# A change to a kernel

A Trainium2 kernel in raw Bass. Each change is traced through the code before it is run; then its result is given, and at the end why.

## The inputs

From the reference program:

~~~python
D_MODEL = 1024
BATCH = 1
SEQ = 256
DEPTH = 2
N_EVEN = (DEPTH + 1) // 2
N_ODD = DEPTH // 2
D_A = D_MODEL // 2
A_CONV = 3
D_B = D_MODEL // 2
POOL_WINDOWS = (2, 4, 8, 16)
POOL_GROUPS = len(POOL_WINDOWS)
POOL_GC = D_B // POOL_GROUPS
EV_IN = 3 * D_A + D_B
EV_MIX = D_A + D_B
D_C = D_MODEL // 2
HEAD_DIM = 64
H_C = D_C // HEAD_DIM
Q_BLOCK = 128
D_D = D_MODEL // 2
D_CONV = 31
OD_IN = 3 * D_C + H_C + 2 * D_D
OD_MIX = D_C + D_D
D_FF = int(math.ceil((8 * D_MODEL / 3) / 256) * 256)
ALPHA = (2.0 * DEPTH) ** 0.25
BETA = (8.0 * DEPTH) ** -0.25
LN_EPS = 1e-5
ATTN_HEADS = 8
ATTN_WIDTH = ATTN_HEADS * HEAD_DIM
GLA_HEADS = 4
GLA_DK = 64
GLA_DV = 128
GLA_K_WIDTH = GLA_HEADS * GLA_DK
GLA_V_WIDTH = GLA_HEADS * GLA_DV
GLA_GATE_RANK = 16
GLA_TAU = 16.0
GLA_CHUNK = 64
MIX_WIDTH = ATTN_WIDTH + GLA_V_WIDTH
IN_WIDTH = 3 * ATTN_WIDTH + 2 * GLA_K_WIDTH + 2 * GLA_V_WIDTH + GLA_GATE_RANK
D_FF_2 = -(-8 * D_MODEL // (3 * 256)) * 256
ROPE_THETA = 500000.0
def setup_inputs(seed=0):
    out = dict(first_inputs(seed))
    for name, value in second_inputs(seed + 1).items():
        if name != "x":
            out[name + "_2"] = value
    return out
def setup_inputs(seed=0):
    import zlib
    import numpy as np
    out = dict(_drawn_inputs(seed))
    spreads = {}
    factors = {'od_cn_b': 3.993}
    for name, (base, spread) in spreads.items():
        noise = np.random.default_rng([zlib.crc32(name.encode()), seed]).standard_normal(out[name].shape)
        drawn = base * np.exp(spread * noise) if base else spread * noise
        out[name] = __import__('jax').numpy.asarray(drawn.astype(out[name].dtype))
    for name, factor in factors.items():
        out[name] = (out[name] * factor).astype(out[name].dtype)
    return out
~~~

## The kernel

This version passes the check below. Parts that the changes do not touch are left out, as marked.

~~~python
from contextlib import ExitStack
import concourse.bass as bass
from concourse import mybir
ALU = mybir.AluOpType
ACT = mybir.ActivationFunctionType
AX_X = mybir.AxisListType.X
F32 = mybir.dt.float32
F32R = mybir.dt.float32r
I32 = mybir.dt.int32
P = 128
D = 1024
SEQ = 256
NT = SEQ // P
KD = D // P
CH = 512
D_FF = 2816
FC = 256
NC = D_FF // FC
KF = D_FF // P
HALF = D // 2
DEPTH = 2
ALPHA = (2.0 * DEPTH) ** 0.25
# ... lines 23 to 27 left out
MASKED = -1e30
# ... lines 29 to 41 left out
LAYERS = ("even", "odd", "hyb", "hyb")
# ... lines 43 to 52 left out
C_IDENT = 0
# ... lines 54 to 62 left out
R_EVCONV, R_PSCALE, R_DW, R_DWB, R_CNG, R_CNB, R_GLAB = 0, 3, 4, 35, 36, 37, 38
N_ROWS = 39
PROW = 16 * 7
PARAMS = 16 * 9
# ... lines 67 to 72 stand in the diff
    i = np.arange(P)
    c[:, C_IDENT:C_IDENT + P] = np.eye(P)
    c[:, C_ONE] = 1.0
    c[:, C_CAUSAL:C_CAUSAL + P] = np.where(i[:, None] >= i[None, :], 0.0, -MASKED)
# ... lines 77 to 105 left out
        self.sem, self.per, self.layers = sem, per, layers
    def at(self, layer, i):
        return self.layers.index(layer) * self.per + i + 1
class Chain:
    def __init__(self, eng, sem):
        self.eng, self.sem, self.n = eng, sem, 0
    def step(self, ins):
        self.n += 1
        ins.then_inc(self.sem, 1)
# ... lines 115 to 117 left out
class Unit:
    def __init__(self, u, j=0):
        self.slot = u % N_W
        self.loads = u // N_W + j + 1
        self.n = u + N_W * j
        self.fresh = u < N_W
def blocks_kernel(nc, a, out):
    ctx = ExitStack()
    with ctx:
        top = [1280]
        def place(name, shape, dt, at=None):
            size = 4
            for n in shape[1:]:
                size *= n
            if at is None:
                at = top[0]
                top[0] += (size + 31) // 32 * 32
            return nc.alloc_sbuf_tensor_at(name, list(shape), dt, offset=at), at
        w_hi, _ = place("w_hi", [P, N_W, 2 * CH], F32R)
        w_lo, at_wl = place("w_lo", [P, N_W, 2 * CH], F32R)
        raw, _ = place("raw", [P, N_W, 2 * CH], F32, at_wl)
        x, _ = place("x", [P, NT, D], F32)
        a_hi, at_a = place("a_hi", [P, KD, SEQ], F32R)
        a_lo, _ = place("a_lo", [P, KD, SEQ], F32R)
        h_hi, at_h = place("h_hi", [P, KF, SEQ], F32R)
        h_lo, at_hl = place("h_lo", [P, KF, SEQ], F32R)
        rows, at_rows = place("rows", [P, 3, D], F32)
        nbuf, _ = place("nbuf", [P, D], F32)
        const, _ = place("const", [P, N_CONST], F32)
        pcol, _ = place("pcol", [P, 4, N_ROWS], F32)
        w_up, _ = place("w_up", [2 * RANK, 2, SEQ], F32)
        tiny_hi, _ = place("tiny_hi", [P, KD, GATES], F32R)
        tiny_lo, _ = place("tiny_lo", [P, KD, GATES], F32R)
        low_w, _ = place("low_w", [P, KD, 2, 2, RANK], F32R)
        fbias, _ = place("fbias", [GATES, 1], F32)
        quads, _ = place("quads", [P, 2, QUADS, 4], F32)
# ... lines 154 to 159 stand in the diff
        squares, _ = place("squares", [P, D], F32, at_s)
        Y_LO = KF - KD
        at_m = at_h + KD * SEQ * 4
# ... lines 163 to 166 left out
        p_qk = scratch("p_qk", [P, NT, D], 0)
        qT, _ = place("qT", [P, 4, SEQ], F32, at_hl + Y_LO * SEQ * 4)
        kT, _ = place("kT", [P, 4, SEQ], F32, at_h)
        p_v = scratch("p_v", [P, NT, CH], 2)
        y_tok = scratch("y_tok", [P, NT, CH], 6)
        N_PROBS = 4
        probs = late("probs", [P, N_PROBS, 3 * P], 0)
        probsT = late("probsT", [P, 2, 3 * P], 6144)
        o_bias, _ = place("o_bias", [P, HEADS, 3 * P], F32, at_rows + 4 * D)
# ... lines 176 to 186 left out
        e_u, _ = place("e_u", [P, 4, PAD + SEQ], F32, at_h)
        e_sA, _ = place("e_sA", [P, 4, PAD + SEQ], F32, at_hl + Y_LO * SEQ * 4)
        e_edge, _ = place("e_edge", [P, 4, PAD], F32, at_hl + (Y_LO + 5) * SEQ * 4)
# ... lines 190 to 204 left out
        o_f, _ = place("o_f", [GATES, 4, SEQ], F32, at_s)
# ... lines 206 to 210 left out
        g_z, _ = place("g_z", [P, 2, SEQ], F32, at_s)
        g_e, _ = place("g_e", [P, 2, SEQ], F32, at_s + 2048)
        g_b, _ = place("g_b", [P, 2, SEQ], F32, at_s + 4096)
        g_lowT, _ = place("g_lowT", [2 * RANK, SEQ], F32, at_s + 6400)
        g_x = scratch("g_x", [P, 2, 2, SEQ], 6)
        g_att, _ = place("g_att", [P, 2 * GLA_H, P], F32, at_h + 4 * SEQ * 4)
        g_far, _ = place("g_far", [P, GLA_H, P], F32, at_hl + (Y_LO + 4) * SEQ * 4)
        ident = const[:, C_IDENT:C_IDENT + P]
# ... lines 219 to 235 left out
        ps = ctx.enter_context(nc.psum_tensor("ps", [P, 8, CH], F32))
        acc, tb = ps[:, 0:4, :], ps[:, 4:8, :]
        IN_BANK = ((0, 2), (1, 3))
        FFN_BANK = ((0, 2), (6, 7), (1, 3))
        FFN_BUF = (0, 1, 0)
        NA = [len(c) for c in COLS]
        U_A, U_B, U_C, U_D, u = [], [], [], [], 0
# ... lines 243 to 254 left out
        def glu_at(l, c, t):
            if isinstance(c, int) and c < 2:
                return 2 * NC * l + 2 * t + c + 1
            return c * 2 + (2 * NC * l + t + 1)
# ... lines 259 to 261 left out
        def sem(name):
            return ctx.enter_context(nc.semaphore(name))
# ... lines 264 to 276 left out
        silu_done, glu_done = sem("silu_done"), sem("glu_done")
        h_turned, h_high, h_low = stage("h_turned", NC), stage("h_high", NC), stage("h_low", NC)
# ... lines 279 to 295 left out
        o_fsum, o_fbiased, o_fcum = (stage(n, 1, [1]) for n in ("o_fsum", "o_fbiased", "o_fcum"))
        o_soft = stage("o_soft", 1, [1])
        cum_kept, cum_spread = sem("cum_kept"), sem("cum_spread")
# ... lines 299 to 304 stand in the diff
        qk_turned, q_out, k_out = stage("qk_turned", 4, attn), stage("q_out", 2, attn), stage("k_out", 2, attn)
        logits, lows, weighed = stage("logits", HEADS, attn), stage("lows", HEADS, attn), stage("weighed", HEADS, attn)
        p_turned, attended = stage("p_turned", HEADS, attn), stage("attended", HEADS, attn)
# ... lines 308 to 322 left out
        def w_ffn(l):
            if l < 2:
                both = a["ffn_w_in"][l].rearrange("(k p) (h c n) -> h p k c n", p=P, h=2, n=FC)
                return both[0], both[1]
            return tuple(a[n][l - 2].rearrange("(k p) (c n) -> p k c n", p=P, n=FC) for n in ("w_gate_2", "w_up_2"))
        def w_down(l):
            return a["ffn_w_out"][l] if l < 2 else a["w_down_2"][l - 2]
# ... lines 330 to 346 left out
        def pre_row(k):
            return rows[:, 2 if is_ln[k] else 1, :]
        def heads(ap, n):
# ... lines 350 to 355 stand in the diff
            else:
                last = {"A": U_A[l] + 3, "B": U_B[l] + KD - 1, "C": U_C[l] + 3, "D": U_D[l] + KF - 1}[phase]
                eng.wait_ge(w_used, c * 4 + (last + 1) if phase in "AC" else last + 1)
# ... lines 359 to 384 left out
        def _(sp):
            def load(v, left, right, split, whole=True, between=None):
                if not v.fresh:
                    sp.wait_ge(w_used, v.n - N_W + 1)
                dst = raw[:, v.slot, :].rearrange("p (i h n) -> p i h n", i=2, h=2) if split else raw[:, v.slot, :]
                sp.dma_start(dst[:, :, 0, :] if split else dst[:, 0:CH], left).then_inc(raw_in[v.slot] if whole else left_in[v.slot], 16)
                if between:
                    between()
                sp.dma_start(dst[:, :, 1, :] if split else dst[:, CH:2 * CH], right).then_inc(raw_in[v.slot], 16)
            def ffn_chunk(l, c, j, unit0):
                gate, up = w_ffn(l)
# ... lines 396 to 401 stand in the diff
            sp.dma_start(ident, a["shape_consts"][:, C_IDENT:C_IDENT + P]).then_inc(const_in, 16)
            load_x(0, 0)
            for l in every:
                win = w_in(l).rearrange("(k p) n -> k p n", p=P)
                for c, col in enumerate(COLS[l]):
                    for q in range(4):
                        load(Unit(U_A[l] + 4 * c + q), win[2 * q, :, col:col + CH], win[2 * q + 1, :, col:col + CH], False,
# ... lines 409 to 412 left out
                        if (l, c, q) == (0, 0, 3):
                            for row, src in prow_rows:
                                sp.dma_start(prow[row:row + src.shape[0], :], src).then_inc(prow_in, 16)
# ... lines 416 to 429 stand in the diff
                    sp.wait_ge(x_ready.sem, x_ready.at(NB - 1, 2 * t + h))
                    sp.dma_start(out[0, P * t:P * (t + 1), half], x[:, t, half]).then_inc(out_done, 16)
            sp.wait_ge(out_done, 16 * 2 * NT)
        @block.tensor
        def _(pe):
            def three_passes(bank, hi, lo, v, part, first, last):
                wh, wl = w_hi[:, v.slot, part], w_lo[:, v.slot, part]
                nc.tensor.matmul(ps[:, bank, :], hi, wh, start=first, stop=False)
                nc.tensor.matmul(ps[:, bank, :], hi, wl, start=False, stop=False)
                return nc.tensor.matmul(ps[:, bank, :], lo, wh, start=False, stop=last)
# ... lines 440 to 446 left out
            def rows_unit(v, hi, lo, first, last, tiles, halves=(0, 1)):
                pe.wait_ge(w_low, v.n + 1)
                for t in tiles:
                    tok = slice(P * t, P * (t + 1))
                    for h in halves:
                        mm = three_passes(2 * t + h, hi[:, tok], lo[:, tok], v, slice(CH * h, CH * (h + 1)), first, last)
                return mm
            def joint_chunk(units, c, banks, free_bank, hook):
                for t in range(NT):
                    free_bank(c, t)
                for q, v in enumerate(units):
                    pe.wait_ge(w_low, v.n + 1)
                    mm = in_unit(v, q, banks[0], 0)
                    if q == 3:
                        mm.then_inc(acc_done, 1)
                    in_unit(v, q, banks[1], 1).then_inc(w_used, 1)
                    hook(c, q)
# ... lines 464 to 472 left out
            def first_passes():
                hi, lo, wh, wl = a_hi[:, 0, 0:P], a_lo[:, 0, 0:P], w_hi[:, 0, 0:CH], w_lo[:, 0, 0:CH]
# ... lines 475 to 509 left out
            def first_chunks(l, phase, u0, banks, free_bank, hook):
                kk = 2 * l + (phase == "C")
                for t in range(NT):
                    for c in range(2):
                        free_bank(c, t)
                        for q in range(4):
                            if c == 0 and q % 2 == 0:
                                pe.wait_ge(x_low.sem, x_low.at(kk, 2 * t + q // 2))
                            if t == 0 and c == 1 and q == (2 if kk == 1 else 3):
                                turn_x(kk, 1)
                            v = Unit(u0 + 4 * c + q)
                            pe.wait_ge(w_low, v.n + 1)
                            mm = in_unit(v, q, banks[c][t], t)
                            if t == 1:
                                mm.then_inc(w_used, 1)
                            elif q == 3:
                                mm.then_inc(acc_done, 1)
                            if t == 1:
                                hook(c, q)
            def out_units(l, units, t, halves=(0, 1)):
                for i in units:
# ... lines 531 to 533 left out
                    mm = rows_unit(Unit(U_B[l] + i), h_hi[:, k, :], h_lo[:, Y_LO + k, :], i == 0, i == KD - 1, (t,), halves)
                    if t == 1:
                        mm.then_inc(w_used, 1)
                    elif i == KD - 1:
                        mm.then_inc(acc_done, 1)
            def down(l):
# ... lines 540 to 547 stand in the diff
                final = l + 1 == len(LAYERS)
                for t in range(NT - final):
                    for k in range(joint, KF):
                        if t == 0 and k % 2 == 0:
                            pe.wait_ge(h_low.sem, h_low.at(l, k // 2))
                        if t == 1 and k == joint + turn_after(2 * l + 1) and l + 1 < len(LAYERS):
                            turn_x(2 * l + 2, 0)
                        mm = rows_unit(Unit(U_D[l] + k), h_hi[:, k, :], h_lo[:, k, :], False, k == KF - 1, (t,))
                        if t == 1:
                            mm.then_inc(w_used, 1)
                        elif k == KF - 1:
                            mm.then_inc(acc_done, 1)
                if final:
                    for h in range(2):
                        for k in range(joint, KF):
                            mm = rows_unit(Unit(U_D[l] + k), h_hi[:, k, :], h_lo[:, k, :], False, k == KF - 1, (1,), (h,))
# ... lines 564 to 567 left out
            def turn_half(t, h):
                pe.wait_ge(const_in, 16)
                pe.wait_ge(x_in[t][h], 16)
                for b in range(4):
                    tr = nc.tensor.transpose(tb[:, 2 * h + t, P * b:P * (b + 1)], x[:, t, CH * h + P * b:CH * h + P * (b + 1)], ident)
                tr.then_inc(x_turned.sem, 1)
            def turn_x(kk, t):
                src = nbuf[:, :] if pre[kk - 1] else x[:, t, :]
                for h in range(2):
                    pe.wait_ge(x_ready.sem, x_ready.at(kk - 1, 2 * t + h))
                    for b in range(4):
                        tr = nc.tensor.transpose(tb[:, h, P * b:P * (b + 1)],
                                                 src[:, CH * h + P * b:CH * h + P * (b + 1)], ident)
                    tr.then_inc(x_turned.sem, 1)
            def turn_blocks(bank, src, col, st):
                for b in range(2):
                    for t in range(NT):
                        tr = nc.tensor.transpose(tb[:, bank, SEQ * b + P * t:SEQ * b + P * (t + 1)],
                                                 src[:, t, col + P * b:col + P * (b + 1)], ident)
                tr.then_inc(st.sem, 1)
            def turn_tile(bank, src, st):
                for b in range(4):
                    tr = nc.tensor.transpose(ps[:, bank, P * b:P * (b + 1)], src[:, P * b:P * (b + 1)], ident)
                tr.then_inc(st.sem, 1)
# ... lines 592 to 609 left out
            def even_hook(c, q):
                if (c, q) == (1, 3):
                    pe.wait_ge(prow_in, PROW)
                    for b in range(4):
                        tr = nc.tensor.transpose(tb[:, 3, N_ROWS * b:N_ROWS * (b + 1)], prow[:, P * b:P * (b + 1)],
                                                 ident[0:N_ROWS, 0:N_ROWS])
                    tr.then_inc(params_turned, 1)
# ... lines 617 to 692 left out
            def turn_conv(t):
                for b in range(4):
                    tr = nc.tensor.transpose(tb[:, 2 + t, P * b:P * (b + 1)], o_acc[b][:, P * t:P * (t + 1)], ident)
# ... lines 696 to 788 left out
            def head_turn(l, h):
# ... lines 790 to 792 left out
                for i in range(3):
                    tr = nc.tensor.transpose(tb[:, 2 + h % 2, P * i:P * (i + 1)], probs[:, h % N_PROBS, P * i:P * (i + 1)], ident)
                tr.then_inc(p_turned.sem, 1)
# ... lines 796 to 815 left out
            def turn_quads(bank, i):
                for g in range(4):
                    for t in range(NT):
                        tr = nc.tensor.transpose(tb[:, bank + g // 2, SEQ * (g % 2) + P * t:SEQ * (g % 2) + P * (t + 1)],
                                                 o_rep[i][:, t, g, :, :].rearrange("p j c -> p (j c)"), ident)
                tr.then_inc(o_turned.sem, 1)
# ... lines 822 to 880 left out
                turn_y(l, g_normed, 0, (1,))
            def turn_y(l, ready, first, tiles=range(NT)):
                src = g_o if ready is g_normed else o_tok if LAYERS[l] == "odd" else y_tok
# ... lines 884 to 898 stand in the diff
                    if c >= 2:
                        pe.wait_ge(a_out, out_at(l, c - 2, t))
                    elif l > 0:
# ... lines 902 to 904 left out
                else:
                    first_chunks(l, "A", U_A[l], IN_BANK, free_in, hook)
                for c in range(1 if l == 0 else 2, NA[l]):
                    joint_chunk([Unit(U_A[l] + 4 * c + q) for q in range(4)], c, IN_BANK[c % 2], free_in, hook)
                if LAYERS[l] == "even":
                    even_rest()
                elif LAYERS[l] == "odd":
                    odd_rest()
                else:
                    hyb_rest(l)
                def free_ffn(c, t):
                    if isinstance(c, int):
# ... lines 917 to 929 stand in the diff
            chain = Chain(act, act_step)
            fed = [0]
            def half_high(u, i):
                act.wait_ge(raw_in[u] if i else left_in[u], 16)
                cols = slice(CH * i, CH * (i + 1))
                nc.scalar.activation(w_hi[:, u, cols], raw[:, u, cols], ACT.Copy).then_inc(w_high if i else left_high, 1)
            def first_split(t, h):
                act.wait_ge(x_turned.sem, 2 * h + t + 1)
                nc.scalar.activation(a_hi[:, 4 * h:4 * h + 4, P * t:P * (t + 1)],
                                     tb[:, 2 * h + t, :].rearrange("p (b n) -> p b n", b=4), ACT.Copy).then_inc(x_high.sem, 1)
            def high(v):
# ... lines 941 to 943 left out
                nc.scalar.activation(w_hi[:, v.slot, :], raw[:, v.slot, :], ACT.Copy).then_inc(w_high, 1)
            def feed(n):
                for u in range(fed[0], min(n, U_END)):
                    high(Unit(u))
                fed[0] = max(fed[0], min(n, U_END))
            def x_split(kk, t):
                for h in range(2):
                    act.wait_ge(x_turned.sem, x_turned.at(kk, 2 * t + h))
                    nc.scalar.activation(a_hi[:, 4 * h:4 * h + 4, P * t:P * (t + 1)],
                                         tb[:, h, :].rearrange("p (b n) -> p b n", b=4), ACT.Copy).then_inc(x_high.sem, 1)
            def load_rows(k):
# ... lines 955 to 958 left out
                for slot, col, row in norm_rows(k):
                    if (k, slot) != (2, 1):
                        act.dma_start(rows[:, slot, col:col + row.shape[0]], row.partition_broadcast(P)).then_inc(rows_in, 16)
            def boundary(k, t):
                l, ffn = divmod(k, 2)
                def settle(before):
                    if pre[k]:
                        act.wait_ge(spread2.sem, spread2.at(k, before))
                    elif not is_ln[k]:
                        act.wait_ge(squared.sem, squared.at(k, before))
# ... lines 969 to 974 left out
                        tile_done(act, t, l, "D" if ffn else "B")
# ... lines 976 to 978 left out
                        tile_done(act, t, l, "D")
# ... lines 980 to 999 left out
            def chunk_out(l, c, t):
                tile_done(act, t, l, "A", c)
                bank, f = acc[:, IN_BANK[c % 2][t], :], ACT.Copy
                if l == 0:
                    dst = (e_pc, e_pv, e_pu, e_pb)[c][:, t, :]
                elif l == 1:
                    dst = (o_d1[:, t, :], o_d2[:, t, :], p_qk[:, t, 0:CH], p_qk[:, t, CH:D], p_v[:, t, :])[c]
                    f = ACT.Sigmoid if c == 1 else f
                else:
                    dst = (g_pqk[:, t, :], p_qk[:, t, 0:CH], p_qk[:, t, CH:D], g_v[:, t, :], g_r[:, t, :], p_v[:, t, :])[c]
                    f = ACT.Silu if c == 4 else f
                nc.scalar.activation(dst, bank, f).then_inc(a_out, 1)
            def blocks(bank):
                return tb[:, bank, :].rearrange("p (b n) -> p b n", b=2)
            def even_step(c):
                if c == 1:
                    act.wait_ge(params_turned, 1)
                    nc.scalar.activation(pcol[:, :, :], tb[:, 3, 0:4 * N_ROWS].rearrange("p (b r) -> p b r", b=4),
                                         ACT.Copy).then_inc(params_out, 1)
                    act.wait_ge(e_turned.sem, e_turned.at(0, 1))
                    for i in range(2):
                        nc.scalar.activation(e_cT[:, 2 * i:2 * i + 2, :], blocks(i), ACT.Copy).then_inc(e_act.sem, 1)
# ... lines 1022 to 1068 left out
            def odd_rest():
# ... lines 1070 to 1078 left out
                for t in range(NT):
                    act.wait_ge(y_turned.sem, y_turned.at(1, 2 + t))
                    for b in range(4):
                        ins = nc.scalar.activation(o_y[:, t, b, :], tb[:, t, P * b:P * (b + 1)], ACT.Silu,
# ... lines 1083 to 1090 left out
            def hyb_step(l, c, end):
                if c == 0:
# ... lines 1093 to 1096 left out
                    for b in range(2):
                        col = 2 * (l - 2) + b
                        ins = nc.scalar.activation(g_z[:, b, :], tb[:, 2, SEQ * b:SEQ * (b + 1)], ACT.Identity,
# ... lines 1100 to 1130 left out
            def linear_squares(l, t):
                act.wait_ge(g_done.sem, g_done.at(l, t))
                for h in range(GLA_H):
                    ins = nc.scalar.activation(nbuf[:, CH * t + P * h:CH * t + P * (h + 1)],
                                               acc[:, 1 + 2 * t, GLA_DV * h:GLA_DV * (h + 1)], ACT.Square,
                                               accum_out=g_ssq[:, t, h:h + 1])
                ins.then_inc(g_spread.sem, 1)
            def q_part(l):
                for i in range(2):
                    act.wait_ge(qk_turned.sem, qk_turned.at(l, i))
                    nc.scalar.activation(qT[:, 2 * i:2 * i + 2, :], blocks(2 + i), ACT.Copy, scale=-SCALE).then_inc(q_out.sem, 1)
            def spread_quads(i, bank):
                act.wait_ge(o_turned.sem, o_turned.at(1, 1 + i))
                turned = tb[:, bank:bank + 2, :].rearrange("p k (b n) -> p (k b) n", b=2)
                for j in range(4):
                    rows_j, n = slice(32 * j, 32 * (j + 1)), min(SEQ, XW - PADT + j)
                    nc.scalar.activation(o_x[i][rows_j, :, PADT - j:PADT - j + n], turned[rows_j, :, 0:n],
                                         ACT.Copy).then_inc(o_quad.sem, 1)
            def k_part(l):
                for i in range(2):
                    act.wait_ge(qk_turned.sem, qk_turned.at(l, 2 + i))
                    nc.scalar.activation(kT[:, 2 * i:2 * i + 2, :], blocks(2 + i), ACT.Copy).then_inc(k_out.sem, 1)
            def turned_weights(l, h):
# ... lines 1154 to 1156 left out
                nc.scalar.activation(probsT[:, h % 2, :], tb[:, 2 + h % 2, 0:3 * P], ACT.Copy).then_inc(p_out(l, h).sem, 1)
            def weights(l, h):
                at = h % N_PROBS
                act.wait_ge(lows.sem, lows.at(l, h))
                for t, part in enumerate((slice(0, P), slice(P, 3 * P))):
                    ins = nc.scalar.activation(probs[:, at, part], probs[:, at, part], ACT.Exp, scale=-1.0,
                                               bias=low_of[:, at, t:t + 1], accum_out=total[:, t, h:h + 1])
                ins.then_inc(weighed.sem, 1)
# ... lines 1165 to 1186 left out
            def split_y(l, which):
                for i in which:
                    b, t, bank = y_part(l, i)
                    act.wait_ge(y_turned.sem, y_turned.at(l, i))
                    nc.scalar.activation(h_hi[:, b:b + 4, P * t:P * (t + 1)],
                                         ps[:, bank, :].rearrange("p (b n) -> p b n", b=4), ACT.Copy).then_inc(y_high.sem, 1)
            def silu_part(l, c, r, t):
                tile_done(act, t, l, "C", c)
# ... lines 1195 to 1204 stand in the diff
            half_high(0, 1)
            half_high(1, 0)
            half_high(1, 1)
# ... lines 1208 to 1213 left out
            for l in every:
                order = [(0, 0), (1, 0), (0, 1), (1, 1)] if l else [(0, 0), (0, 1), (1, 0), (1, 1)]
                order += [(c, t) for c in range(2, NA[l]) for t in range(NT)]
                for c, t in order:
# ... lines 1218 to 1229 left out
                    if t == 1:
# ... lines 1231 to 1237 left out
                        elif LAYERS[l] == "hyb":
                            hyb_step(l, c, end)
                        elif 0 < c < NA[l] - 1:
# ... lines 1241 to 1244 left out
                if LAYERS[l] == "even":
                    even_rest()
                    feed(U_C[l] + 4)
                elif LAYERS[l] == "odd":
# ... lines 1249 to 1251 left out
                after_boundary(2 * l, U_C[l])
                silu_part(l, 0, 0, 0)
                x_split(2 * l + 1, 1)
                feed(U_C[l] + N_W)
# ... lines 1256 to 1262 stand in the diff
                if l == 0:
                    act.dma_start(const[:, P:C_POOL], a["shape_consts"][:, P:C_POOL]).then_inc(const_in, 16)
                    act.dma_start(quads[:, :, :, :].rearrange("p b q g -> p (b q g)"), a["dw_quads"]).then_inc(quads_in, 16)
# ... lines 1266 to 1278 stand in the diff
        def _(dve):
            chain = Chain(dve, dve_step)
            fed = [0]
            V = nc.vector
            def low(v):
                dve.wait_ge(w_high, v.n + 1)
                V.tensor_tensor(w_lo[:, v.slot, :], raw[:, v.slot, :], w_hi[:, v.slot, :].bitcast(F32), ALU.subtract).then_inc(w_low, 1)
            def feed(n):
                for u in range(fed[0], min(n, U_END)):
                    low(Unit(u))
                fed[0] = max(fed[0], min(n, U_END))
            def half_low(u, i):
                dve.wait_ge(w_high if i else left_high, u + 1)
                cols = slice(CH * i, CH * (i + 1))
                V.tensor_tensor(w_lo[:, u, cols], raw[:, u, cols], w_hi[:, u, cols].bitcast(F32),
                                ALU.subtract).then_inc(w_low if i else left_low, 1)
            def first_split(t, h):
                dve.wait_ge(x_high.sem, 2 * h + t + 1)
                part = slice(4 * h, 4 * h + 4), slice(P * t, P * (t + 1))
                V.tensor_tensor(a_lo[:, part[0], part[1]], tb[:, 2 * h + t, :].rearrange("p (b n) -> p b n", b=4),
                                a_hi[:, part[0], part[1]].bitcast(F32), ALU.subtract).then_inc(x_low.sem, 1)
            def x_split(kk, t):
                for h in range(2):
                    dve.wait_ge(x_high.sem, x_high.at(kk, 2 * t + h))
                    part = slice(4 * h, 4 * h + 4), slice(P * t, P * (t + 1))
                    V.tensor_tensor(a_lo[:, part[0], part[1]], tb[:, h, :].rearrange("p (b n) -> p b n", b=4),
                                    a_hi[:, part[0], part[1]].bitcast(F32), ALU.subtract).then_inc(x_low.sem, 1)
            def boundary(k, t, first=0, second=0):
# ... lines 1307 to 1312 left out
                    tile_done(dve, t, l, "D" if ffn else "B")
                if is_ln[k]:
                    for h in range(2):
                        xh = x[:, t, CH * h:CH * (h + 1)]
                        ins = V.scalar_tensor_tensor(xh, xh, ALPHA, acc[:, 2 * t + h, :], ALU.mult, ALU.add)
                        if h == 0:
                            chain.step(ins)
                    ins.then_inc(acc_read.sem, 1)
# ... lines 1321 to 1334 left out
                    for h in range(2):
                        part = slice(CH * h, CH * (h + 1))
                        ins = V.scalar_tensor_tensor(xt[:, part], xt[:, part], rstd[:, t:t + 1], rows[:, 1, part], ALU.mult, ALU.add)
                        if not pre[k]:
                            ins.then_inc(x_ready.sem, 1)
# ... lines 1340 to 1343 left out
                else:
                    if t == 1 and k + 1 < NB:
                        dve.wait_ge(x_turned.sem, x_turned.at(k + 1, 1))
                    if (k, t) == (NB - 1, 1):
# ... lines 1348 to 1350 left out
                        V.tensor_tensor(nbuf[:, CH:D], acc[:, 2 * t + 1, :], rows[:, 0, CH:D], ALU.mult).then_inc(acc_read.sem, 1)
                    else:
                        V.tensor_tensor(nbuf[:, CH:D], acc[:, 2 * t + 1, :], rows[:, 0, CH:D], ALU.mult).then_inc(half_gained.sem, 1)
# ... lines 1354 to 1364 left out
                    ins = V.scalar_tensor_tensor(xt, nbuf[:, :], rstd[:, t:t + 1], xt, ALU.mult, ALU.add)
                if not pre[k]:
                    dve.wait_ge(x_ready.sem, x_ready.at(k, 2 * t + 1))
                else:
                    ins.then_inc(x_sum.sem, 1)
# ... lines 1370 to 1394 left out
            def blocks(bank):
                return tb[:, bank, :].rearrange("p (b n) -> p b n", b=2)
# ... lines 1397 to 1459 left out
            def convolve(n):
                for _ in range(min(n, len(taps))):
                    k, b = taps.pop(0)
                    w, src = pcol[:, b, R_DW + k:R_DW + k + 1], o_pad[:, b, k:k + SEQ]
                    if k == 0:
                        ins = V.tensor_scalar(o_acc[b][:, :], src, w, pcol[:, b, R_DWB:R_DWB + 1], ALU.mult, ALU.add)
                    else:
                        chain.settle(tap_step[b])
                        ins = V.scalar_tensor_tensor(o_acc[b][:, :], src, w, o_acc[b][:, :], ALU.mult, ALU.add)
# ... lines 1469 to 1614 left out
            def keep(l, n):
                dve.wait_ge(g_pair.sem, g_pair.at(l, n))
                for par in range(2):
                    pair = tb[:, par, :]
                    if n == 0:
                        ins = V.copy_predicated(g_att[:, 4 * par:4 * par + 4, :],
                                                ident.bitcast(I32).unsqueeze(1).broadcast_to([P, 4, P]),
                                                pair.rearrange("p (i n) -> p i n", i=4))
                    elif n == 1:
                        ins = V.tensor_copy(g_far[:, 2 * par:2 * par + 2, :], pair[:, 0:2 * P].rearrange("p (i n) -> p i n", i=2))
                    else:
                        m = LEVELS[n - 1]
                        dst = g_att[:, 4 * par:4 * par + 4, :].rearrange("p i (j s m) -> p i j s m", s=2, m=m)[:, :, :, 1, :]
                        mask = right(const[:, C_LEVEL + P * (n - 2):C_LEVEL + P * (n - 1)].bitcast(I32), m)
                        src = pair[:, 0:2 * P].rearrange("p (i j m) -> p i j m", i=4, m=m)
                        ins = V.copy_predicated(dst, mask.unsqueeze(1).broadcast_to([P, 4, P // (2 * m), m]), src)
                    if par == 0:
                        chain.step(ins)
                ins.then_inc(g_kept.sem, 1)
            def linear_norm(l, t):
                dve.wait_ge(g_rooted.sem, g_rooted.at(l, t))
                for h in range(GLA_H):
                    cols = slice(GLA_DV * h, GLA_DV * (h + 1))
                    ins = V.scalar_tensor_tensor(g_o[:, t, cols], acc[:, 1 + 2 * t, cols], g_rstd[:, t, h:h + 1], g_r[:, t, cols],
# ... lines 1639 to 1641 left out
                ins.then_inc(g_normed.sem, 1)
# ... lines 1643 to 1652 left out
            def k_part(l):
                for i in range(2):
                    dve.wait_ge(qk_turned.sem, qk_turned.at(l, 2 + i))
                    V.tensor_copy(kT[:, 2 * i:2 * i + 2, :], blocks(2 + i)).then_inc(k_out.sem, 1)
            def head_lows(l, h):
# ... lines 1658 to 1661 left out
                for t, part in enumerate((slice(0, P), slice(P, 3 * P))):
                    bias = o_bias[:, h, part] if LAYERS[l] == "odd" else const[:, C_DIL + part.start:C_DIL + part.stop]
                    ins = V.tensor_tensor_reduce(probs[:, at, part], tb[:, h % 2, part], bias, 1.0, -3.0 * MASKED, ALU.add, ALU.min,
# ... lines 1665 to 1667 left out
                ins.then_inc(lows.sem, 1)
# ... lines 1669 to 1687 left out
            def turned_weights(l, h):
# ... lines 1689 to 1691 left out
                V.tensor_copy(probsT[:, h % 2, :], tb[:, 2 + h % 2, 0:3 * P]).then_inc(p_odd_v.sem, 1)
# ... lines 1693 to 1703 left out
            def split_y(l, which):
                for i in which:
                    b, t, bank = y_part(l, i)
                    tok = slice(P * t, P * (t + 1))
                    dve.wait_ge(y_high.sem, y_high.at(l, i))
                    V.tensor_tensor(h_lo[:, Y_LO + b:Y_LO + b + 4, tok], ps[:, bank, :].rearrange("p (b n) -> p b n", b=4),
# ... lines 1710 to 1723 stand in the diff
            first_split(1, 0)
            half_low(0, 1)
            half_low(1, 0)
# ... lines 1727 to 1733 left out
            for l in every:
# ... lines 1735 to 1737 left out
                for c in range(1, NA[l]):
# ... lines 1739 to 1743 left out
                    elif LAYERS[l] == "hyb":
                        hyb_step(l, c, end)
                    elif c < NA[l] - 1:
# ... lines 1747 to 1750 left out
                elif LAYERS[l] == "odd":
                    odd_rest()
                else:
                    hyb_rest(l)
# ... lines 1755 to 1776 stand in the diff
        def _(pool):
            chain = Chain(pool, pool_step)
            nc.gpsimd.memset(minus_half, -0.5).then_inc(set_up, 1)
# ... lines 1780 to 1782 left out
            for l, col in ((1, OD_F), (2, HY_LOW), (3, HY_LOW)):
                c0, w = TINY[l]
                src = w_in(l)[:, col:col + w].rearrange("(k p) n -> p k n", p=P)
                for k in (slice(0, KD // 2), slice(KD // 2, KD)):
                    if sent:
                        pool.wait_ge(params_in, 16 * sent)
                    nc.gpsimd.dma_start(tiny_raw[:, k, c0:c0 + w], src[:, k, :]).then_inc(params_in, 16)
# ... lines 1790 to 1794 left out
            def root(dst, src, scale, eps, st, n):
                chain.step(nc.gpsimd.tensor_scalar(dst, src, scale, eps, ALU.mult, ALU.add))
                chain.settle()
                nc.gpsimd.tensor_tensor(dst, dst, minus_half[:, 0:n], ALU.pow).then_inc(st.sem, 1)
            def boundary(k):
                for t in range(NT):
                    one = slice(t, t + 1)
                    if is_ln[k]:
                        pool.wait_ge(spread.sem, spread.at(k, t))
                        root(rstd[:, one], mv[:, t, 1:2], 1.0, LN_EPS, scaled, 1)
                    else:
# ... lines 1806 to 1808 left out
                        nc.gpsimd.tensor_tensor(rstd[:, one], rstd[:, one], minus_half[:, 0:1], ALU.pow).then_inc(scaled.sem, 1)
# ... lines 1810 to 1846 left out
~~~

## The check

Each version is built for the chip and then run in the instruction-level simulator with its race detector on. The run must end, and the outputs must be finite and agree with the reference within bounds. A version can fail by a data race, a semaphore race, a deadlock, NaN or inf, wrong values, a read of memory that it has not written, or a refusal by the build. The simulator fills memory that was never written with NaN and refuses most reads of bytes that still belong to an earlier tile.

## Change 1, to the kernel above

~~~diff
--- before.py
+++ after.py
@@ -67,6 +67,7 @@
 N_W = 12
 HALVED = 3
 LOOP = 3
+MOVE_AFTER = {3: NC - 4, 7: NC - 3, 11: NC - 2, 13: NC - 1}
 def shape_constants():
     import numpy as np
     c = np.zeros((P, N_CONST), np.float32)
@@ -154,6 +155,8 @@
         stat, _ = place("stat", [P, 160], F32)
         silu, at_s = place("silu", [P, 2, NT, FC], F32)
         glu, _ = place("glu", [P, 2, NT, FC], F32)
+        turned, _ = place("turned", [P, LOOP, 4, 2, NT, 32], F32)
+        moved, _ = place("moved", [P, LOOP, 4, 2 * NT, 32], F32)
         assert top[0] <= nc.SBUF_PARTITION_SIZE_BYTES, top[0]
         tiny_raw, _ = place("tiny_raw", [P, KD, TINY_W], F32, at_s)
         prow, _ = place("prow", [N_ROWS, HALF], F32, at_s + 4096)
@@ -299,6 +302,7 @@
         o_built, o_edged, o_quad = stage("o_built", 2, [1]), stage("o_edged", 2, [1]), stage("o_quad", 8, [1])
         o_tapped, o_fourth = stage("o_tapped", 2, [1]), stage("o_fourth", 2, [1])
         quads_in = sem("quads_in")
+        moved_in = [sem(f"moved_in{r}") for r in range(LOOP)]
         o_conv, o_back, o_spread, o_scaled = stage("o_conv", 1, [1]), stage("o_back", NT, [1]), stage("o_spread", NT, [1]), stage("o_scaled", NT, [1])
         o_normed, o_silu = stage("o_normed", NT, [1]), stage("o_silu", NT, [1])
         roped = stage("roped", 1, hyb)
@@ -350,6 +354,9 @@
             return ap.rearrange("p (h d) -> p h d", h=n)
         def level_view(ap, m):
             return ap.rearrange("p b (j s m) -> p (b j) s m", s=2, m=m)
+        def moved_at(l, c):
+            r = c % LOOP
+            return 64 * (len(range(r, NC, LOOP)) * l + c // LOOP + 1)
         def tile_done(eng, t, l, phase, c=0):
             if t == 0:
                 eng.wait_ge(acc_done, acc_at(l, phase, c))
@@ -396,6 +403,18 @@
                 for q in range(4):
                     k = slice(2 * q, 2 * q + 2)
                     load(Unit(unit0 + q, j), gate[:, k, c, :], up[:, k, c, :], True)
+            def move(l, c):
+                r = c % LOOP
+                sp.wait_ge(h_turned.sem, h_turned.at(l, c))
+                if c >= LOOP:
+                    sp.wait_ge(h_low.sem, h_low.at(l, c - LOOP))
+                elif l > 0:
+                    sp.wait_ge(h_low.sem, h_low.at(l - 1, NC - 1))
+                row = LOOP * 2 * FC
+                for a in range(4):
+                    one = turned[32 * a:32 * (a + 1), r, :, :, :, :]
+                    src = bass.AP(tensor=one.tensor, offset=one.offset, ap=[[P, 4], [row, 32], [1, P]])
+                    sp.dma_start(moved[:, r, a, :, :].rearrange("p f j -> p (f j)"), src).then_inc(moved_in[r], 16)
             def load_x(t, h):
                 half = slice(CH * h, CH * (h + 1))
                 sp.dma_start(x[:, t, half], a["x"][0, P * t:P * (t + 1), half]).then_inc(x_in[t][h], 16)
@@ -416,14 +435,15 @@
                 wo = w_out(l).rearrange("(k p) n -> k p n", p=P)
                 for i, k in enumerate(out_order(l)):
                     load(Unit(U_B[l] + i), wo[k, :, 0:CH], wo[k, :, CH:D], False)
-                for c in range(2):
+                for c in range(NC):
                     ffn_chunk(l, c, 0, U_C[l] + 4 * c)
-                with sp.Fori(0, (NC - 2) // LOOP) as j:
-                    for r in range(LOOP):
-                        ffn_chunk(l, j * LOOP + (2 + r), j, U_C[l] + 4 * (2 + r))
+                    if c >= 4:
+                        move(l, c - 4)
                 wd = w_down(l).rearrange("(k p) n -> k p n", p=P)
                 for k in range(KF):
                     load(Unit(U_D[l] + k), wd[k, :, 0:CH], wd[k, :, CH:D], False)
+                    if k in MOVE_AFTER:
+                        move(l, MOVE_AFTER[k])
             for t in range(NT):
                 for h in range(2):
                     half = slice(CH * h, CH * (h + 1))
@@ -540,8 +560,6 @@
                 joint = KF - KD
                 pe.wait_ge(glu_done, glu_at(l, NC - 2, 1))
                 for k in range(joint):
-                    if k == 2:
-                        turn_ffn(l, NC - 1, FFN_BUF[(NC - 1) % LOOP])
                     if k % 2 == 0:
                         pe.wait_ge(h_low.sem, h_low.at(l, k // 2))
                     rows_unit(Unit(U_D[l] + k), h_hi[:, k, :], h_lo[:, k, :], k == 0, False, (0, 1)).then_inc(w_used, 1)
@@ -884,15 +902,6 @@
                 for t in tiles:
                     pe.wait_ge(ready.sem, ready.at(l, t))
                     turn_tile(y_part(l, first + t)[2], src[:, t, :], y_turned)
-            def turn_ffn(l, c, buf):
-                pe.wait_ge(glu_done, glu_at(l, c, 1))
-                if not isinstance(c, int) or c > 0:
-                    pe.wait_ge(h_low.sem, c + h_low.at(l, 0) - 1)
-                for b in range(2):
-                    for t in range(NT):
-                        tr = nc.tensor.transpose(tb[:, 0, SEQ * b + P * t:SEQ * b + P * (t + 1)],
-                                                 glu[:, buf, t, P * b:P * (b + 1)], ident)
-                tr.then_inc(h_turned.sem, 1)
             for l in every:
                 hook = {"even": even_hook, "odd": odd_hook, "hyb": hyb_hook(l)}[LAYERS[l]]
                 def free_in(c, t):
@@ -917,13 +926,11 @@
                         pe.wait_ge(acc_read.sem, acc_read.at(2 * l, t))
                     else:
                         pe.wait_ge(glu_done, c * 2 + (2 * NC * l + t - 3))
-                first_chunks(l, "C", U_C[l], FFN_BANK, free_ffn, lambda c, q: turn_ffn(l, 0, 0) if (c, q) == (1, 1) else None)
+                first_chunks(l, "C", U_C[l], FFN_BANK, free_ffn, lambda c, q: None)
                 with pe.Fori(0, (NC - 2) // LOOP) as j:
                     for r in range(LOOP):
                         units = [Unit(U_C[l] + 4 * (2 + r) + q, j) for q in range(4)]
-                        before = FFN_BUF[(1 + r) % LOOP]
-                        joint_chunk(units, j * LOOP + (2 + r), FFN_BANK[(2 + r) % LOOP], free_ffn,
-                                    lambda c, q: turn_ffn(l, j * LOOP + (1 + r), before) if q == 1 else None)
+                        joint_chunk(units, j * LOOP + (2 + r), FFN_BANK[(2 + r) % LOOP], free_ffn, lambda c, q: None)
                 down(l)
         @block.scalar
         def _(act):
@@ -1195,10 +1202,11 @@
                 if not isinstance(c, int):
                     act.wait_ge(glu_done, c * 2 + (2 * NC * l + t - 1))
                 nc.scalar.activation(silu[:, FFN_BUF[r], t, :], ps[:, FFN_BANK[r][t], 0:FC], ACT.Silu).then_inc(silu_done, 1)
-            def ffn_split(l, c):
-                act.wait_ge(h_turned.sem, c + h_turned.at(l, 0))
-                dst = h_hi[:, :, :].rearrange("p (c b) n -> p c b n", b=2)[:, c, :, :]
-                nc.scalar.activation(dst, blocks(0), ACT.Copy).then_inc(h_high.sem, 1)
+            def ffn_split(l, c, r, n):
+                act.wait_ge(moved_in[r], n)
+                dst = h_hi[:, :, :].rearrange("p (c b) (t a j) -> p c (b t) a j", b=2, t=NT, a=4)[:, c, :, :, :]
+                src = moved[:, r, :, :, :].rearrange("p a f j -> p f a j")
+                nc.scalar.activation(dst, src, ACT.Copy).then_inc(h_high.sem, 1)
             first_split(0, 0)
             half_high(0, 0)
             first_split(1, 0)
@@ -1256,7 +1264,6 @@
                 silu_part(l, 1, 1, 0)
                 silu_part(l, 0, 0, 1)
                 feed(U_C[l] + 4 + N_W)
-                ffn_split(l, 0)
                 silu_part(l, 1, 1, 1)
                 feed(U_C[l] + 8 + N_W)
                 load_rows(2 * l + 1)
@@ -1266,13 +1273,15 @@
                 with act.Fori(0, (NC - 2) // LOOP) as j:
                     for r in range(LOOP):
                         c = j * LOOP + (2 + r)
-                        ffn_split(l, j * LOOP + (1 + r))
+                        ffn_split(l, j * LOOP + r, r, j * 64 + moved_at(l, r))
                         for t in range(NT):
                             silu_part(l, c, (2 + r) % LOOP, t)
                         for q in range(4):
                             high(Unit(U_C[l] + 4 * (2 + r) + N_W + q, j))
                 fed[0] += 4 * (NC - 2)
-                ffn_split(l, NC - 1)
+                ffn_split(l, NC - 2, (NC - 2) % LOOP, moved_at(l, NC - 2))
+                feed(U_D[l] + 14)
+                ffn_split(l, NC - 1, (NC - 1) % LOOP, moved_at(l, NC - 1))
                 feed(U_D[l] + KF - KD + N_W)
                 after_boundary(2 * l + 1, U_D[l] + KF)
         @block.vector
@@ -1710,14 +1719,19 @@
                                     h_hi[:, b:b + 4, tok].bitcast(F32), ALU.subtract).then_inc(y_low.sem, 1)
             def glu_part(l, c, r, t):
                 dve.wait_ge(silu_done, glu_at(l, c, t))
-                if not isinstance(c, int):
-                    dve.wait_ge(h_turned.sem, c + (h_turned.at(l, 0) - 1))
                 V.tensor_tensor(glu[:, FFN_BUF[r], t, :], silu[:, FFN_BUF[r], t, :], ps[:, FFN_BANK[r][t], FC:2 * FC],
                                 ALU.mult).then_inc(glu_done, 1)
-            def ffn_split(l, c):
+            def glu_turn(l, c, r, t):
+                dve.wait_ge(glu_done, glu_at(l, c, t))
+                ins = V.transpose(turned[:, r, :, :, t, :].rearrange("p q b j -> p b q j"), glu[:, FFN_BUF[r], t, :])
+                if t:
+                    ins.then_inc(h_turned.sem, 1)
+            def ffn_split(l, c, r):
                 dve.wait_ge(h_high.sem, c + h_high.at(l, 0))
-                hi, lo = (u[:, :, :].rearrange("p (c b) n -> p c b n", b=2)[:, c, :, :] for u in (h_hi, h_lo))
-                V.tensor_tensor(lo, blocks(0), hi.bitcast(F32), ALU.subtract).then_inc(h_low.sem, 1)
+                hi, lo = (u[:, :, :].rearrange("p (c b) (t a j) -> p c (b t) a j", b=2, t=NT, a=4)[:, c, :, :, :]
+                          for u in (h_hi, h_lo))
+                src = moved[:, r, :, :, :].rearrange("p a f j -> p f a j")
+                V.tensor_tensor(lo, src, hi.bitcast(F32), ALU.subtract).then_inc(h_low.sem, 1)
             V.memset(nbuf[:, 0:P + SEQ], 0.0).then_inc(blank_set, 1)
             first_split(0, 0)
             half_low(0, 0)
@@ -1755,22 +1769,29 @@
                 after_boundary(2 * l, U_C[l])
                 glu_part(l, 0, 0, 0)
                 x_split(2 * l + 1, 1)
+                glu_turn(l, 0, 0, 0)
                 feed(U_C[l] + N_W)
                 glu_part(l, 1, 1, 0)
                 glu_part(l, 0, 0, 1)
+                glu_turn(l, 1, 1, 0)
+                glu_turn(l, 0, 0, 1)
                 feed(U_C[l] + 4 + N_W)
-                ffn_split(l, 0)
                 glu_part(l, 1, 1, 1)
+                glu_turn(l, 1, 1, 1)
                 feed(U_C[l] + 8 + N_W)
                 with dve.Fori(0, (NC - 2) // LOOP) as j:
                     for r in range(LOOP):
-                        ffn_split(l, j * LOOP + (1 + r))
+                        ffn_split(l, j * LOOP + r, r)
                         for t in range(NT):
                             glu_part(l, j * LOOP + (2 + r), (2 + r) % LOOP, t)
+                        for t in range(NT):
+                            glu_turn(l, j * LOOP + (2 + r), (2 + r) % LOOP, t)
                         for q in range(4):
                             low(Unit(U_C[l] + 4 * (2 + r) + N_W + q, j))
                 fed[0] += 4 * (NC - 2)
-                ffn_split(l, NC - 1)
+                ffn_split(l, NC - 2, (NC - 2) % LOOP)
+                feed(U_D[l] + 14)
+                ffn_split(l, NC - 1, (NC - 1) % LOOP)
                 feed(U_D[l] + KF - KD + N_W)
                 after_boundary(2 * l + 1, U_D[l] + KF)
         @block.gpsimd
~~~

### Trace

1. Hunks in order.
 - `MOVE_AFTER` = {3:7, 7:8, 11:9, 13:10}, with NC=11.
 - New SBUF `turned` and `moved`, placed after `glu`.
 - Three semaphores `moved_in[r]`, and `moved_at`.
 - SP gains `move`. Its Fori over chunks becomes a Python loop, with moves after chunks 4..10 and after D units 3, 7, 11, 13.
 - PE loses `turn_ffn` (PSUM bank 4, `h_turned`, waits on `glu_done` and `h_low`).
 - ACT `ffn_split` reads `moved` instead of bank 4, two chunks late.
 - DVE gains `glu_turn` (now increments `h_turned`). `ffn_split` reads `moved`. `glu_part` loses its `h_turned` wait. A `feed(U_D[l] + 14)` stands between the last two splits on ACT and DVE.

2. Space. `turned` is 3·4·2·2·32·4 = 6144 bytes and `moved` is 3·4·4·32·4 = 6144, so growth is 12288. The visible fixed buffers, scratch start included, come to about 195 KiB before the growth. `N_CONST`, `GATES` and `QUADS` are left out, so no total can be formed. The assert compares with `nc.SBUF_PARTITION_SIZE_BYTES`, whose value is not printed. 224 KiB would hold it; 208 KiB would be in danger. This stays a risk.

3. Transpose indices. The Trainium skill's VectorE page says the DVE transpose works on independent 32×32 blocks. Input column block 4b+q goes to `p b q j`, so `turned[32a+i, r, q, b, t, j]` = glu at token 128t+32a+j, feature 128b+32q+i. Input and output each have 256 elements per partition, and the output needs three free dims. Both lie in SBUF from partition 0. The page names no dtype limit for this transpose, and whether the builder wants equal ranks is not shown.

4. `move` indices. `row = LOOP * 2 * FC` = 1536, which equals 3·4·2·2·32, one partition's elements. The source `[[P, 4], [row, 32], [1, P]]` starts at partition 32a, slot r. Read flat, it walks q, then partition 32a+i, then the 128 elements (b,t,j). The destination `[128,128]` puts it at partition 32q+i, giving `moved[32q+i, r, a, (b,t), j]`. That is feature 32q+i of block b, token 128t+32a+j.
 The consumer views `h_hi` as `p c (b t) a j`. Since b steps 256 and t steps 128, (b t) is one step of 128 with count 4, and `p a f j -> p f a j` matches it. Flat values are right.

5. Is that source legal? Its partition walk is in dim 1 and dim 0 steps 128 elements inside a row. The Trainium skill's DMA page warns that the DGE takes the partition from dim 0 only and applies later steps inside that partition's row. On silicon the 32 steps of 6144 bytes would therefore run along partition 32a, far beyond `turned`. The page says such patterns build and run, with only the plain transposed form rejected by neuron-cc. The SBUF page adds that an access pattern's flat indexing reads such a step as a move to another partition. The check runs in a simulator; whether that follows the flat reading or the chip's is not printed. This is the heaviest open risk, and also a fault on a real chip. The source is `[4,32,128]` against a 2-D destination, with equal counts of 16384.

6. Semaphore values. Each move makes four DMAs of 16, so 64. Residues 0, 1, 2 hold 4, 4, 3 chunks. Layer 0 chunk 0 waits 64; chunk 4 (j=1, r=1) waits 64+64 = 128; chunk 9 waits 64·(0+3+1) = 256; chunk 10 waits 256. Layer 1 residue 2 starts at 64·(3+1) = 256, after three moves. Can another move fill the count early? `move(l, c)` first waits `h_low.at(l, c - LOOP)`, or the previous layer's last, so one move per residue is in flight and every wait needs the full total.

7. Reuse of `turned`. `glu_turn(c)` overwrites slot c%3, last read by move c-3. On DVE, `ffn_split(c-3)` came earlier and waited `h_high`, which ACT raised only after `moved_in`. For c=5: split 2 precedes in trip 4. For c=10: split 7 in trip 9. Layer change: chunk 9's split precedes the next chunk 0. Reuse of `moved` is closed by the `h_low` wait in `move`; ACT's read is earlier than DVE's by `h_high`.

8. `glu` reuse. `FFN_BUF` = (0,1,0), so chunks 2 and 3 share buffer 0. `glu_part(3)` now follows `glu_turn(2)` on the same DVE queue: read first, then write. The VectorE page describes a pipeline flush between DVE instructions, so a later write does not overtake. `glu_turn` opens with `dve.wait_ge(glu_done, glu_at(l, c, t))`, so its read after write is waited. Chunks 0 and 1 count 1, 2, 3, 4 in the order (0,0), (1,0), (0,1), (1,1), and the calls follow it. `h_turned` is raised once per chunk at t=1, the t=0 transpose being earlier on the same FIFO.

9. Deadlock, first trips. Chunk 3's load needs chunk 0 used, chunk 4's needs chunk 1. Then move 0 needs `glu_turn(0,·,1)`, which on DVE follows only `feed(U_C[l] + N_W)`, that is chunks through 2. `feed(U_C[l] + 8 + N_W)` needs chunk 4, loaded before move 0. Trip c=2 splits chunk 0, turns 2, then lowers chunk 5, loaded before move 1.
 Middle: turn 6 follows split 4 and low of chunk 8. Move 4 follows chunk 8's load, and move 6 comes after chunk 10. The order holds.

10. Deadlock, last trips. D0–3 load once chunk 8 is used, then move 7. Trip 9 splits 7 and lowers D4–7, loaded before move 8. Trip 10 splits 8, turns 10 and lowers D8–11, loaded before move 9. Split 9 follows. D12 and D13 need D0 and D1 used; PE's D0 needs only `glu_done` of chunk 9, `h_low` of chunk 0 and low weights, all available. `feed(U_D[l] + 14)` takes exactly D12 and D13; move 10 follows D13, then split 10. No cycle appears; a feed of 15 would have made one.

11. Removed PE waits. `turn_ffn` had waited chunk 10's `glu_done`, protecting banks 6 and 7. In `down` the t=0 loop still waits `h_low.at(l, k // 2)` at k=20, chunk 10, which follows turn 10 and so both glu reads. D writes banks 0–3: chunk 8 held 1 and 3, chunk 9 held 0 and 2, covered by the kept chunk-9 wait. No bank conflict follows.

12. SP's static loop gives units U_C+4c+q at j=0, the same `n` and slot as the old Unit(u, j). `a` is shadowed only inside `move`. The subtraction has two SBUF inputs, both from partition 0, so the quadrant warning does not apply.

13. Weighing. Ordering, counts, slots and the final trips close. The riskiest new access is the `move` source, closed numerically by `row = LOOP * 2 * FC` under flat reading, but contrary to the chip's dim-0 rule. A refusal there, or over space, is the likeliest failure. The forecast leans slightly to a pass in the simulator.

Verdict before the run: it passes the check (chance of passing: 55 in 100).

### Result

The version was refused by the build.

~~~text
ValueError: I-261: neuron-cc cannot compile the DMA traced at kernel.py:417. Its source access pattern on turned_70 is [[128, 4], [1536, 32], [1, 128]] ([step, count] in elements, after Bass reshaped it to match the other side), starting at element 0. Dim 0 has a step of 128, but dim 0 on SB visits partitions, which are 1536 elements apart in this tensor. To stay inside one partition, make that partition dim 0 with a count of 1 and put the steps in later dims, for example tile[p : p + 1, :].rearrange("o (a b) -> o a b", b=...). To visit several partitions, step a multiple of 1536 elements, or issue one DMA for each step of dim 0.
  line 1866, in kernel: result = run_bass_kernel_spmd(nc, [arrays], core_ids=[0])
~~~

## Trying a fix

Step 5 found it: `[[P, 4], [row, 32], [1, P]]` is the message's `[[128, 4], [1536, 32], [1, 128]]`, with step 128 in dim 0 where partitions lie 1536 apart. Each q needs its own DMA, so a move raises `moved_in` by 256, in both printed counts.

~~~diff
--- before.py
+++ after.py
@@ -357,5 +357,5 @@
         def moved_at(l, c):
             r = c % LOOP
-            return 64 * (len(range(r, NC, LOOP)) * l + c // LOOP + 1)
+            return 256 * (len(range(r, NC, LOOP)) * l + c // LOOP + 1)
         def tile_done(eng, t, l, phase, c=0):
             if t == 0:
@@ -411,9 +411,9 @@
                 elif l > 0:
                     sp.wait_ge(h_low.sem, h_low.at(l - 1, NC - 1))
-                row = LOOP * 2 * FC
                 for a in range(4):
-                    one = turned[32 * a:32 * (a + 1), r, :, :, :, :]
-                    src = bass.AP(tensor=one.tensor, offset=one.offset, ap=[[P, 4], [row, 32], [1, P]])
-                    sp.dma_start(moved[:, r, a, :, :].rearrange("p f j -> p (f j)"), src).then_inc(moved_in[r], 16)
+                    for q in range(4):
+                        src = turned[32 * a:32 * (a + 1), r, q, :, :, :].rearrange("p b t j -> p (b t j)")
+                        dst = moved[32 * q:32 * (q + 1), r, a, :, :].rearrange("p f j -> p (f j)")
+                        sp.dma_start(dst, src).then_inc(moved_in[r], 16)
             def load_x(t, h):
                 half = slice(CH * h, CH * (h + 1))
@@ -1274,5 +1274,5 @@
                     for r in range(LOOP):
                         c = j * LOOP + (2 + r)
-                        ffn_split(l, j * LOOP + r, r, j * 64 + moved_at(l, r))
+                        ffn_split(l, j * LOOP + r, r, j * 256 + moved_at(l, r))
                         for t in range(NT):
                             silu_part(l, c, (2 + r) % LOOP, t)
~~~

Each source now walks 32 whole partitions and 128 contiguous elements, and its destination matches. Sixteen DMAs of 16 give 256 per move, at most 4096 on residues 0 and 1 over four layers. The build reached the DMA, so the space assert had passed. `V.transpose` takes a 2-D input and a 4-D output, the main hidden risk. Order is unchanged, so a pass is favoured. Chance of passing: 70 in 100.

The patched version failed with a data race.

~~~text
RaceCondition: Single-core race (core 0)
WRITE(glu_69) without proper synchronization with prior op READ(glu_69) which is DVE instruction #123, but this WRITE is only synchronized with DVE instructions through #122.
Prior Instruction I-10113 : DVE StreamTranspose wait:S[glu_done]>=R[DVE_tmp_10104] out=[dt.float32@turned_70_set+1024:[[1536, 128], [64, 2], [128, 4], [1, 32]]] in=[dt.float32@glu_69_set:[[1024, 128], [1, 256]]] 
Current Instruction I-10151 : DVE TensorTensor wait:S[silu_done]>=R[DVE_tmp_10148] out=[dt.float32@glu_69_set:[[1024, 128], [1, 256]]] in=[dt.float32@silu_68_set:[[1024, 128], [1, 256]], dt.float32@ps_set+256:[[4096, 128], [1, 256]]] op=AluOpType.mult  update:S[glu_done]++1
~~~

### A second try, on top of the first

The run shows the first fault gone: the build finished, and a race that it hid now appears. The prior READ is `glu_turn`: `turned` +1024 is slot 2 at 512 elements a slot, t=0, so the chunk has r=2 in `turned`. The WRITE is `glu_part` from `ps` +256, bank 0, so its r is 0: chunk 2, then chunk 3, both in buffer 0 by `FFN_BUF`. Step 8 trusted the DVE queue, but the check counts DVE only through #122, and the read is #123. Before chunk 3 only `ffn_split(1)` comes, which vouches for chunk 1's turn. The change deleted `glu_part`'s `h_turned` wait. A repair must wait for turn c-1; the deleted count `c + (h_turned.at(l, 0) - 1)` is that. It also covers chunks 6 and 9, with the same slip.

~~~diff
--- before.py
+++ after.py
@@ -1720,4 +1720,6 @@
             def glu_part(l, c, r, t):
                 dve.wait_ge(silu_done, glu_at(l, c, t))
+                if not isinstance(c, int):
+                    dve.wait_ge(h_turned.sem, c + (h_turned.at(l, 0) - 1))
                 V.tensor_tensor(glu[:, FFN_BUF[r], t, :], silu[:, FFN_BUF[r], t, :], ps[:, FFN_BANK[r][t], FC:2 * FC],
                                 ALU.mult).then_inc(glu_done, 1)
~~~

The t=1 transpose of chunk c-1 raises `h_turned` after the t=0 one on the same queue, so the wait covers both reads. It stands earlier on DVE and waits on nothing from chunk c, so no cycle arises. Chunks 0 and 1 of a later layer follow `ffn_split` of chunk 10, whose `h_high` wait follows its move. What remains is a later race or wrong values in code that the run had not reached; a pass is likely. Chance of passing: 80 in 100.

The patched version passed the check.

The pass confirms both repairs together in the simulator; the patched version was not run on a chip. The patch cures both faults. It gives up four DMAs a move for sixteen, and the deletion of the `h_turned` wait. That wait also binds chunks that need none; `r == 0` alone would do. The second cause's "only `ffn_split(1)` comes" is false: `ffn_split(0)` comes earlier too, and leaves chunk 2's turn equally uncovered.

## Why change 1 failed

Two rules decide the case. The build's message states the first: dim 0 of a DMA's access pattern on SBUF visits partitions, so, as the message puts it, to visit several its step must be a multiple of one partition's elements. Before the change the turned chunk stayed in PSUM bank 4, and no DMA carried it across partitions.

The race report states the second: a write over bytes that an earlier instruction read needs proper synchronization with that read, even where both stand in the DVE queue. Before the change the reader of `glu` was a TensorE transpose, and `glu_part` waited for its `h_turned`. The reader then moved to DVE, and the wait went with the old reader although the shared buffer stayed.

On a chip. The build refuses this version, so no program exists and nothing reaches a chip.

The trace in hindsight. Step 5 reached the exact lines and the dim-0 rule, then relied on the DMA page's statement that such a pattern "Builds and runs" and that neuron-cc rejects only the plain transposed form. That row is about a later dim that steps whole partitions; what the build refused is dim 0's own step of 128 elements. Step 5 then asked how the simulator reads the pattern, although each version is built for the chip first. Step 13's phrase "closed numerically by `row = LOOP * 2 * FC`" closed only the flat order; the step rightly named a refusal there as the likeliest failure, and still leaned to a pass. Its "Ordering, counts, slots and the final trips close" is false for the ordering, because of the race on `glu`.

Step 8 saw that chunks 2 and 3 share buffer 0, but let the queue and a pipeline flush stand for a wait. The VectorE page adds that a next op that is not held starts earlier, and the race detector asked for an explicit order, which the patched version supplies by putting the `h_turned` wait back into `glu_part`. Step 2's space risk did not bite: the assert stands before the refused DMA.

One side remark is also false, though it did not decide the result. Step 10's "a feed of 15 would have made one" does not follow from the printed lines: move 10 waits for turn 10 and for `h_low` of chunk 7, and D14's load then waits for the use of D2, which needs `h_low` of chunk 1, so nothing there waits for split 10. Step 11's list for bank 4 leaves out `turn_half`, which writes `tb[:, 0, ...]` for t=0, h=0.

To carry over. When a change hand-builds an access pattern for an SBUF side of a DMA, check that dim 0 steps whole partitions of that tensor before checking the flat order. If dim 0 has a count above 1 and, starting at element 0, a step smaller than one partition's elements, forecast a refusal. When a reader moves to the writer's own engine, keep a wait or an explicit drain between the read and the next write unless another chain of waits already covers it.
